# A change to a kernel

A Trainium2 kernel in Tile. Each change is traced through the code before it is run; then its result is given, and at the end why.

## The inputs

From the reference program:

~~~python
D_MODEL = 1024
BATCH = 1
SEQ = 512
DEPTH = 2
GRID_W = 64
CTX_LEN = 256
CONV_WIDTH = 512
CONV_K = 31
N_HEADS = 8
QK_DIM = 64
V_DIM = 2 * QK_DIM
ATTN_WIDTH = N_HEADS * V_DIM
QK_COLS = N_HEADS * 2 * QK_DIM
D_FF = 4 * D_MODEL
ROPE_BASE = 10000.0
N_FREQ_AXIS = QK_DIM // 4
Q_BLOCK = 128
EPS = 1e-6
CONV_OFF = 0
Q_OFF = CONV_OFF + 2 * CONV_WIDTH
K_OFF = Q_OFF + QK_COLS
V_OFF = K_OFF + QK_COLS
GATE_OFF = V_OFF + ATTN_WIDTH
IN_COLS = GATE_OFF + 2 * D_MODEL
kernel_name = "hybrid_conformer_diffattn_dit_block"
_drawn_inputs = setup_inputs
def setup_inputs(seed: int = 0) -> dict:
    key = jax.random.key(seed)
    ks = jax.random.split(key, 26)
    f = jnp.float32
    nrm = lambda k, shape, s: (jax.random.normal(k, shape, f) * s).astype(f)
    return {
        "x": nrm(ks[0], (BATCH, SEQ, D_MODEL), 1.0),
        "c": nrm(ks[1], (BATCH, D_MODEL), 1.0),
        "ctx": nrm(ks[2], (BATCH, CTX_LEN, D_MODEL), 1.0),
        "c_ctx": nrm(ks[3], (D_MODEL,), 1.0),
        "w_ada": nrm(ks[4], (DEPTH, D_MODEL, 6 * D_MODEL), 0.5 * D_MODEL ** -0.5),
        "b_ada": nrm(ks[5], (DEPTH, 6 * D_MODEL), 0.02),
        "norm1_g": 1.0 + nrm(ks[6], (DEPTH, D_MODEL), 0.02),
        "w_in": nrm(ks[7], (DEPTH, D_MODEL, IN_COLS), D_MODEL ** -0.5),
        "b_gate": nrm(ks[8], (DEPTH, 2 * D_MODEL), 0.02),
        "q_norm_g": 1.0 + nrm(ks[9], (DEPTH, QK_DIM), 0.02),
        "k_norm_g": 1.0 + nrm(ks[10], (DEPTH, QK_DIM), 0.02),
        "lam_q": nrm(ks[11], (DEPTH, 2, QK_DIM), 0.1),
        "lam_k": nrm(ks[12], (DEPTH, 2, QK_DIM), 0.1),
        "attn_norm_g": 1.0 + nrm(ks[13], (DEPTH, V_DIM), 0.02),
        "w_dw": nrm(ks[14], (DEPTH, CONV_K, CONV_WIDTH), CONV_K ** -0.5),
        "b_dw": nrm(ks[15], (DEPTH, CONV_WIDTH), 0.02),
        "conv_ln_g": 1.0 + nrm(ks[16], (DEPTH, CONV_WIDTH), 0.02),
        "conv_ln_b": nrm(ks[17], (DEPTH, CONV_WIDTH), 0.02),
        "w_conv_out": nrm(ks[18], (DEPTH, CONV_WIDTH, D_MODEL), CONV_WIDTH ** -0.5),
        "w_attn_out": nrm(ks[19], (DEPTH, ATTN_WIDTH, D_MODEL), ATTN_WIDTH ** -0.5),
        "w_out": nrm(ks[20], (DEPTH, D_MODEL, D_MODEL), D_MODEL ** -0.5),
        "norm2_g": 1.0 + nrm(ks[21], (DEPTH, D_MODEL), 0.02),
        "w_mlp1": nrm(ks[22], (DEPTH, D_MODEL, D_FF), D_MODEL ** -0.5),
        "w_mlp2": nrm(ks[23], (DEPTH, D_FF, D_MODEL), D_FF ** -0.5),
    }
def setup_inputs(seed=0):
    import zlib
    import numpy as np
    out = dict(_drawn_inputs(seed))
    spreads = {}
    factors = {'norm1_g': 8.0,
     'b_gate': 8.0,
     'q_norm_g': 8.0,
     'k_norm_g': 8.0,
     'lam_q': 6.775,
     'lam_k': 5.47,
     'attn_norm_g': 8.0,
     'b_dw': 8.0,
     'conv_ln_g': 8.0,
     'conv_ln_b': 8.0,
     'norm2_g': 4.277}
    for name, (base, spread) in spreads.items():
        noise = np.random.default_rng([zlib.crc32(name.encode()), seed]).standard_normal(out[name].shape)
        drawn = base * np.exp(spread * noise) if base else spread * noise
        out[name] = __import__('jax').numpy.asarray(drawn.astype(out[name].dtype))
    for name, factor in factors.items():
        out[name] = (out[name] * factor).astype(out[name].dtype)
    return out
~~~

## The kernel

This version passes the check below. Parts that the changes do not touch are left out, as marked.

~~~python
import math
from contextlib import ExitStack
import concourse.bass as bass
import concourse.tile as tile
from concourse import mybir
from concourse._compat import with_exitstack
F32 = mybir.dt.float32
F32R = mybir.dt.float32r
AF = mybir.ActivationFunctionType
ALU = mybir.AluOpType
AX = mybir.AxisListType
P = 128
D = 1024
KT = D // P
SEQ = 512
CTX = 256
NT = SEQ + CTX
NTT = NT // P
DEPTH = 2
H = 8
QK = 64
CW = 512
CT = CW // P
TAPS = 31
PAD = TAPS // 2
FF = 4096
EPS = 1e-6
Q_OFF = 2 * CW
K_OFF = Q_OFF + D
V_OFF = K_OFF + D
G_OFF = V_OFF + D
ZW = PAD + SEQ + PAD + CTX + PAD
ZC = PAD + SEQ + PAD
C_ID, C_ONE, C_SGN, C_COS, C_SIN, C_END = 0, 128, 256, 384, 640, 896
R_BADA, R_N1, R_N2, R_BG, R_BDW, R_LNG, R_LNB, R_ANG, R_C, R_CC, R_END = (
    0, 48, 56, 64, 80, 84, 88, 92, 93, 101, 109)
LAT = slice(0, SEQ)
CTXS = slice(SEQ, NT)
def f32(ap):
    return ap.bitcast(F32)
# ... lines 41 to 47 left out
):
    nc = tc.nc
    PSUM = bass.MemoryType.PSUM
    DRAM = bass.MemoryType.DRAM
    cpool = ctx.enter_context(tc.tile_pool(name="cpool", bufs=1))
    lpool = ctx.enter_context(tc.tile_pool(name="lpool", bufs=2))
    wpool = ctx.enter_context(tc.tile_pool(name="wpool", bufs=2))
    hpool = ctx.enter_context(tc.tile_pool(name="hpool", bufs=1))
    spool = ctx.enter_context(tc.tile_pool(name="spool", bufs=2))
    dpool = ctx.enter_context(tc.tile_pool(name="dpool", bufs=1, space=DRAM))
    psA = ctx.enter_context(tc.tile_pool(name="psA", bufs=2, space=PSUM))
    def mm_tile(name):
        return psA.tile([P, 512], F32, tag="mm", name=name)
    def split(hi, lo, src, lo_eng=None):
        nc.scalar.activation(out=hi, in_=src, func=AF.Copy)
        (lo_eng or nc.vector).tensor_tensor(out=lo, in0=src, in1=f32(hi), op=ALU.subtract)
    def raw_slab(src, name):
        r = state["tp"].tile([P, KT, 256], F32, tag="raw", name=name, bufs=state["nraw"])
        nc.sync.dma_start(r, src)
        return r
    def load_slab(src, name, shape=(KT, 256), lo_eng=None):
        r = state["tp"].tile([P, *shape], F32, tag="raw", name=f"r_{name}", bufs=state["nraw"])
        if isinstance(src, (list, tuple)):
            for dst, s in src:
                nc.sync.dma_start(r[:, :, dst], s)
        else:
            state["load"] = nc.sync.dma_start(r, src)
        hi = wpool.tile([P, *shape], F32R, tag="whi", name=f"h_{name}")
        lo = wpool.tile([P, *shape], F32R, tag="wlo", name=f"l_{name}")
        half = shape[0] // 2
        engs = lo_eng if isinstance(lo_eng, tuple) else (lo_eng, lo_eng)
        for k, eng in zip((slice(0, half), slice(half, shape[0])), engs):
            split(hi[:, k], lo[:, k], r[:, k], eng)
        return hi, lo
    def rows(src, col0, ncols):
        return src[:, col0 : col0 + ncols].rearrange("(k p) n -> p k n", p=P)
    def mm3(ps, st, mv, first, last):
        (sh, sl), (mh, ml) = st, mv
        nc.tensor.matmul(ps, sh, mh, start=first, stop=False)
        nc.tensor.matmul(ps, sh, ml, start=False, stop=False)
        nc.tensor.matmul(ps, sl, mh, start=False, stop=last)
    def fm_block(ps, w, m0, a, toks, nk=KT, lo_last=False):
# ... lines 90 to 101 left out
    cst = cpool.tile([P, C_COS], F32, name="cst")
    nc.sync.dma_start(cst, consts[:, :C_COS])
    ident = cst[:, C_ID : C_ID + P]
    ones = cst[:, C_ONE : C_ONE + P]
    mhalf = cpool.tile([P, 8], F32, name="mhalf")
    nc.gpsimd.memset(mhalf, -0.5)
    xs_d = [dpool.tile([P, KT, NT], F32, name=f"xs_d{i}") for i in range(DEPTH)]
    at_d = [dpool.tile([H, P, NT], F32, name=f"at_d{i}") for i in range(DEPTH)]
    rs_d = [dpool.tile([H, SEQ if i == DEPTH - 1 else NT], F32, name=f"rs_d{i}")
            for i in range(DEPTH)]
    state = {}
    both = nc.vector, nc.gpsimd
    first = {}
    def qk_slab(i, h, lo_eng=None):
        return load_slab([(slice(0, P), rows(w_in[i], Q_OFF + h * P, P)),
                          (slice(P, 256), rows(w_in[i], K_OFF + h * P, P))], f"wqk{i}_{h}",
                         lo_eng=lo_eng)
    def v_slab(i, pr, lo_eng=None):
        return load_slab(rows(w_in[i], V_OFF + 256 * pr, 256), f"wv{i}_{pr}", lo_eng=lo_eng)
    def layer_params(i):
        L = {}
        mi = state["mi"]
        sm = state["tp"].tile([P, 512], F32, tag="t2k", bufs=state["nt"], name=f"sm{i}")
        sm = sm[:, : 2 * P].rearrange("p (a b) -> p a b", a=2)
        nc.sync.dma_start(sm, small[i])
        ps = mi(f"smps{i}")
        for j in range(2):
            nc.tensor.transpose(ps[:, j * P : j * P + P], sm[:, j], ident)
        both = lpool.tile([P, 2, P], F32, tag="cols", name=f"cols{i}")
        nc.vector.tensor_copy(both.rearrange("p a b -> p (a b)"), ps[:, : 2 * P])
        cols = L["cols"] = both[:, 0]
        L["wdc"] = both[:, 1]
        tmp = state["tp"].tile([P, 512], F32, tag="t2k", bufs=state["nt"], name=f"lp{i}")
        gr = lpool.tile([P, 2, QK], F32, tag="gr", name=f"gr{i}", bufs=1)
        nc.sync.dma_start(gr[:, 0, :], q_norm_g[i].partition_broadcast(P))
        nc.sync.dma_start(gr[:, 1, :], k_norm_g[i].partition_broadcast(P))
        nc.vector.tensor_scalar(gr[:, 1, :], gr[:, 1, :], 8.0, None, ALU.mult)
        cs = state["tp"].tile([P, 512], F32, tag="t2k", bufs=state["nt"], name=f"cs{i}")
        nc.sync.dma_start(cs, consts[:, C_COS:C_END])
        cosT = cs[:, :256].rearrange("p (t d) -> p t d", t=4)
        sinT = cs[:, 256:].rearrange("p (t d) -> p t d", t=4)
        tC = lpool.tile([P, 4, 2, QK], F32, tag="tC", name=f"tC{i}", bufs=1)
        tS = lpool.tile([P, 4, 2, QK], F32, tag="tS", name=f"tS{i}", bufs=1)
        hq = QK // 2
        for s in range(2):
            nc.vector.tensor_tensor(
                out=tC[:, :, s, :], in0=cosT,
                in1=gr[:, s, :].unsqueeze(1).to_broadcast([P, 4, QK]), op=ALU.mult)
            for a, b in ((0, hq), (hq, 0)):
                nc.vector.tensor_tensor(
                    out=tS[:, :, s, a : a + hq], in0=sinT[:, :, a : a + hq],
                    in1=gr[:, s, b : b + hq].unsqueeze(1).to_broadcast([P, 4, hq]),
                    op=ALU.mult)
        L["gr"], L["tC"], L["tS"] = gr, tC, tS
        lam_init = 0.8 - 0.6 * math.exp(-0.3 * i)
        lq, lk = tmp[0:2, 2 * QK : 3 * QK], tmp[0:2, 3 * QK : 4 * QK]
        nc.sync.dma_start(lq, lam_q[i])
        nc.sync.dma_start(lk, lam_k[i])
        nc.vector.tensor_tensor(out=lq, in0=lq, in1=lk, op=ALU.mult)
        ls = tmp[0:2, 4 * QK : 4 * QK + 1]
        nc.vector.tensor_reduce(out=ls, in_=lq, axis=AX.X, op=ALU.add)
        nc.scalar.activation(out=ls, in_=ls, func=AF.Exp)
        ps = mi(f"lamps{i}")
        nc.tensor.matmul(ps[:, 0:1], cst[0:2, C_SGN : C_SGN + P], ls, start=True, stop=True)
        nlam = lpool.tile([P, 1], F32, tag="nlam", name=f"nlam{i}")
        nc.vector.tensor_scalar(nlam, ps[:, 0:1], -lam_init, None, ALU.add)
        L["nlam"] = nlam
        ag = lpool.tile([P, 1], F32, tag="ag", name=f"ag{i}")
        nc.vector.tensor_scalar(ag, cols[:, R_ANG : R_ANG + 1], 1.0 - lam_init, None, ALU.mult)
        L["ag"] = ag
        L["ad"] = lpool.tile([P, 2, 48], F32, tag="ad", name=f"ad{i}")
        L["A1"] = lpool.tile([P, 2, KT], F32, tag="A1", name=f"A1{i}")
        L["A2"] = lpool.tile([P, 2, KT], F32, tag="A2", name=f"A2{i}")
        return L
    def ada_slab(i, L, s):
        mi = state["mi"]
        r = raw_slab(rows(w_ada[i], 256 * s, 256), f"ada{i}_{s}")
        ps = mi(f"adaps{i}_{s}")
        for k in range(KT):
            j = k % 4
            nc.tensor.matmul(ps[32 * j : 32 * j + 32, :256], cvec[:, k, :], r[:, k, :],
                             start=k < 4, stop=k >= 4, tile_position=(0, 32 * j))
        if state["nt"] == 3:
            sb = state["tp"].tile([P, 512], F32, tag="t2k", bufs=3, name=f"adasb{i}_{s}")[:, :256]
        else:
            sb = spool.tile([P, 512], F32, tag="dg", name=f"adasb{i}_{s}", bufs=1)[:, :256]
        nc.scalar.activation(out=sb, in_=ps[:, :256], func=AF.Copy)
        pc = ps[:, 256:512]
        for m in range(2):
            nc.tensor.transpose(pc[:, m * P : m * P + P], sb[:, m * P : m * P + P], ident)
        ad = L["ad"][:, :, 2 * s : 2 * s + 2]
        for q in range(2):
            nc.vector.tensor_reduce(
                out=ad[:, q], in_=pc.rearrange("p (m j r) -> p m j r", m=2, j=4)[:, :, :, q],
                axis=AX.X, op=ALU.add)
        nc.vector.tensor_tensor(
            out=ad, in0=ad,
            in1=L["cols"][:, R_BADA + 2 * s : R_BADA + 2 * s + 2].unsqueeze(1)
            .to_broadcast([P, 2, 2]),
            op=ALU.add)
    def ada_gain(L, which, ks=slice(0, KT)):
        par, r0, nm = ((1, R_N1, "A1"), (4, R_N2, "A2"))[which]
        for s in range(2):
            nc.vector.scalar_tensor_tensor(
                out=L[nm][:, s, ks], in0=L["ad"][:, s, par * KT + ks.start : par * KT + ks.stop],
                scalar=1.0, in1=L["cols"][:, r0 + ks.start : r0 + ks.stop],
                op0=ALU.add, op1=ALU.mult)
    def rstd_bcast(colsum, n, scale, name):
        ms = spool.tile([P, 8], F32, tag="ms", name=f"ms_{name}")
        nc.vector.tensor_scalar(ms[:, :n], colsum, scale, EPS, ALU.mult, ALU.add)
        nc.gpsimd.tensor_tensor(out=ms[:, :n], in0=ms[:, :n], in1=mhalf[:, :n], op=ALU.pow)
        dg = spool.tile([P, 4, P], F32, tag="dg", name=f"dg_{name}", bufs=1)
        for t in range(n):
            nc.vector.tensor_scalar(dg[:, t, :], ident, ms[:, t : t + 1], None, ALU.mult)
        return dg
    def bcast(ps, dg, n):
        nc.tensor.matmul(ps[:, : n * P], ones, dg[:, :n, :].rearrange("p t d -> p (t d)"),
                         start=True, stop=True)
    def norm_mod(xt, acc, toks, s, A, sh, hh, hl, name):
        mi = state["mi"]
        n = (toks.stop - toks.start) // P
        W = n * P
        ps = mi(f"nc_{name}")
        for t in range(n):
            lo = toks.start + t * P
            nc.tensor.matmul(ps[:, t : t + 1], acc[:, lo : lo + P], ones[:, 0:1],
                             start=True, stop=True)
        dg = rstd_bcast(ps[:, :n], n, 1.0 / D, name)
        rb = mi(f"nb_{name}")
        bcast(rb, dg, n)
        for k in range(KT):
            u = state["xp"].tile([P, 512], F32, tag="u", bufs=3, name=f"nu_{name}_{k}")
# ... lines 234 to 236 left out
            o = u[:, :W] if k % 2 else hh[:, k, toks]
            nc.scalar.activation(out=o, in_=u[:, :W], func=AF.Identity, bias=sh[:, s, k : k + 1])
            if k % 2:
                split(hh[:, k, toks], hl[:, k, toks], u[:, :W], nc.gpsimd)
            else:
                nc.vector.scalar_tensor_tensor(
                    out=hl[:, k, toks], in0=u[:, :W], scalar=sh[:, s, k : k + 1],
                    in1=f32(hh[:, k, toks]), op0=ALU.add, op1=ALU.subtract)
    def sumsq(acc, xt, k, toks, name):
        if k == 0:
            nc.scalar.activation(out=acc[:, toks], in_=xt[:, k, toks], func=AF.Square)
        else:
            sq = state["xp"].tile([P, 512], F32, tag="u", bufs=3, name=f"nsq_{name}_{k}")
            W = toks.stop - toks.start
            nc.scalar.activation(out=sq[:, :W], in_=xt[:, k, toks], func=AF.Square)
            nc.vector.tensor_tensor(out=acc[:, toks], in0=acc[:, toks], in1=sq[:, :W], op=ALU.add)
    xpool = tc.tile_pool(name="xpool0", bufs=1, side="right", reuse_waits="tile")
    xp = xpool.__enter__()
    mpool = tc.tile_pool(name="mi0", bufs=2, space=PSUM)
    mp = mpool.__enter__()
    state["mi"] = lambda name: mp.tile([P, 512], F32, tag="mi", name=name)
    state["tp"], state["nraw"], state["nt"] = xp, 4, 3
    XN = xp.tile([P, KT, NT], F32, tag="XN", name="XN0")
    X = xp.tile([P, KT, NT], F32, tag="X", name="X0")
    stp_ = tc.tile_pool(name="stage", bufs=4, reuse_waits="tile")
    stp = stp_.__enter__()
    xns = [stp.tile([P, D], F32, tag="xn", name=f"xn{t}", bufs=2) for t in range(NTT)]
    xrs = []
    for t in range(NTT):
        xr = stp.tile([P, D], F32, tag="xr", name=f"xr{t}", bufs=4)
        src = x[0, t * P : t * P + P, :] if t < 4 else ctx_in[0, (t - 4) * P : (t - 3) * P, :]
        nc.sync.dma_start(xr, src)
        xrs.append(xr)
        if t == 1:
            L = layer_params(0)
    w_qk = qk_slab(0, 0, nc.gpsimd)
    def flip(dst, src, t, name):
        for h in range(2):
            ps = mm_tile(f"{name}_{h}")
            for k in range(4):
                nc.tensor.transpose(ps[:, k * P : k * P + P],
                                    src[:, (4 * h + k) * P : (4 * h + k + 1) * P], ident)
            o = dst[:, 4 * h : 4 * h + 4, t * P : t * P + P]
            i_ = ps.rearrange("p (k d) -> p k d", k=4)
            if h == 0:
                nc.scalar.activation(out=o, in_=i_, func=AF.Copy)
            else:
                nc.vector.tensor_copy(o, i_)
    rs = xp.tile([P, 8], F32, name="rs")
    for t in range(NTT):
        xn = xns[t]
        nc.scalar.activation(out=xn, in_=xrs[t], func=AF.Square, accum_out=rs[:, t : t + 1])
        r = rs[:, t : t + 1]
        nc.vector.tensor_scalar(r, r, 1.0 / D, EPS, ALU.mult, ALU.add)
        nc.gpsimd.tensor_tensor(out=r, in0=r, in1=mhalf[:, 0:1], op=ALU.pow)
        nc.vector.tensor_scalar(xn, xrs[t], r, None, ALU.mult)
        flip(X, xrs[t], t, f"xT{t}")
        flip(XN, xn, t, f"nT{t}")
    cvec = cpool.tile([P, KT, 32], F32, name="cvec")
    nc.gpsimd.memset(cvec, 0.0)
    sg = xp.tile([P, 16], F32, name="sg")
    nc.scalar.activation(out=sg, in_=L["cols"][:, R_C : R_C + 16], func=AF.Sigmoid)
    for s in range(2):
        nc.vector.tensor_tensor(
            out=cvec[:, :, s], in0=L["cols"][:, R_C + 8 * s : R_C + 8 * s + 8],
            in1=sg[:, 8 * s : 8 * s + 8], op=ALU.mult)
    hh = hpool.tile([P, KT, NT], F32R, tag="hh", name="h1h_0")
    hl = hpool.tile([P, KT, NT], F32R, tag="hl", name="h1l_0")
    ps_qk = [mm_tile(f"qk0_0_{t}") if t < 2 else
             mp.tile([P, 512], F32, tag="q0", name=f"qk0_0_{t}", bufs=4) for t in range(NTT)]
    def qk_part(k):
        for t in range(NTT):
            ts = slice(t * P, t * P + P)
            mm3(ps_qk[t][:, :256], (hh[:, k, ts], hl[:, k, ts]),
                (w_qk[0][:, k, :], w_qk[1][:, k, :]), k == 0, k == KT - 1)
# ... lines 312 to 332 left out
    def turn_tile(name):
        return mp.tile([P, 512], F32, tag="q0", name=name, bufs=4)
    for i in range(DEPTH):
        last = i == DEPTH - 1
# ... lines 337 to 340 left out
        cols = L["cols"]
        wi = w_in[i]
        qpool = tc.tile_pool(name=f"qpool{i}", bufs=2, side="right", reuse_waits="tile")
        qp = qpool.__enter__()
        apool = tc.tile_pool(name=f"apool{i}", bufs=2, reuse_waits="tile")
        ap = apool.__enter__()
        state["tp"], state["nraw"] = ap, 1
        def tp_tile(name):
            return pX.tile([P, 512], F32, tag="tp", name=name)
        def hst(k, t):
            s = slice(t * P, t * P + P)
            return hh[:, k, s], hl[:, k, s]
        zt = [None] * CT
        Z = None
        conv_w = {}
        CONV_NEXT = {("a", 0): ("a", 1), ("a", 1): ("g", 0), ("g", 0): ("g", 1)}
        def conv_load(part, s):
            return load_slab(rows(wi, (CW if part == "g" else 0) + 256 * s, 256), f"wc{part}{i}_{s}")
        def conv_a(s):
            nonlocal Z
            if Z is None:
                Z = qp.tile([P, CT, ZC if last else ZW], F32, tag="qk", name=f"z{i}")
# ... lines 363 to 365 left out
            for m in range(2):
                cc = 2 * s + m
                z = zt[cc] = Z[:, cc]
                for g in groups:
                    W = g.stop - g.start
# ... lines 371 to 377 left out
        def conv_g(s):
            w = conv_w.pop(("g", s), None) or conv_load("g", s)
            for m in range(2):
                cc = 2 * s + m
                for g in groups:
                    W = g.stop - g.start
# ... lines 384 to 386 left out
                    sgt = ap.tile([P, 768], F32, tag="e0", name=f"sg{i}_{cc}_{g.start}", bufs=2)
# ... lines 388 to 393 left out
        wg = {}
        def gate_slab(half, s, lo_eng=None):
            wg[half, s] = load_slab(rows(wi, G_OFF + half * D + 256 * s, 256),
                                    f"wg{i}_{half}_{s}", lo_eng=lo_eng)
        def conv_g1_ahead():
            g = conv_g(1)
            yield next(g)
            gate_slab(1, 0, nc.gpsimd)
            yield from g
            gate_slab(1, 1)
        sqs = [ap.tile([P, 4, QK + 1], F32, tag=f"sqe{n}", name=f"sqe{i}_{n}", bufs=1) for n in range(2)]
# ... lines 405 to 409 left out
        def qk_head(h):
            pre = first.pop("ps") if h == 0 else []
            w = first.pop("w") if h == 0 else qk_slab(i, h, both)
            QA = qp.tile([P, 4 * NT + 2 * nv], F32R, tag="qk", name=f"qk{i}_{h}")
            QH = QA[:, : 4 * NT].rearrange("p (g d) -> p g d", g=4)
            QL = QA[:, 4 * NT :].rearrange("p (g d) -> p g d", g=2)
            R = ap.tile([P, NTT, 4], F32, tag="rqk", name=f"rqk{i}_{h}")
            QKt[h] = QH, QL
            def project(t):
# ... lines 419 to 422 left out
                rw = ap.tile([P, 4, QK], F32, tag="rw", name=f"rw{i}_{h}_{t}", bufs=4)
# ... lines 424 to 432 left out
                d = ap.tile([P, 4, 2, QK], F32, tag="dup", name=f"dup{i}_{h}_{t}", bufs=3)
                if t < 4:
                    a = ap.tile([P, 4, QK], F32, tag="sc", name=f"ra{i}_{h}_{t}", bufs=4)
                    b = ap.tile([P, 4, QK], F32, tag="sc", name=f"rb{i}_{h}_{t}", bufs=4)
# ... lines 437 to 469 left out
            def ctx_keys():
                ps = mm_tile(f"kc{i}_{h}")
                fm_block(ps[:, :CTX], w, P, lambda k: (hh[:, k], hl[:, k]), CTXS)
                kc = ap.tile([P, 4, QK], F32, tag="sc", name=f"kc{i}_{h}", bufs=4)
                kc = kc.rearrange("p g d -> p (g d)")
                nc.scalar.activation(out=kc, in_=ps[:, :CTX], func=AF.Copy)
                return kc
            def ctx_norm(kc):
# ... lines 478 to 480 left out
                rw = ap.tile([P, 4, QK], F32, tag="rw", name=f"rwc{i}_{h}", bufs=4)
# ... lines 482 to 490 left out
                d = ap.tile([P, 4, 2, QK], F32, tag="dup", name=f"dupc{i}_{h}", bufs=3)
# ... lines 492 to 496 left out
            def ctx_turn(d):
                tp = mm_tile(f"kcD{i}_{h}")
                for g in range(4):
                    nc.tensor.transpose(tp[:, g * P : g * P + P],
                                        d[:, g].rearrange("p a d -> p (a d)"), ident)
                tpv = tp.rearrange("p (j m d) -> p m j d", j=2, m=2)
                o = QH[:, 2:4, CTXS].rearrange("p m (j d) -> p m j d", j=2)
                nc.scalar.activation(out=o, in_=tpv, func=AF.Copy)
                nc.vector.tensor_tensor(out=o[QK:], in0=tpv[QK:], in1=f32(o[QK:]),
                                        op=ALU.subtract)
# ... lines 507 to 526 left out
        def with_late(gen):
            old, late[:] = list(late), []
            for c_ in gen:
                yield c_
                if old:
                    old.pop(0)()
                    yield 0.5
            for f_ in old:
                f_()
                yield 0.5
        def v_pair(pr):
            w = first.pop("v") if pr == 0 and "v" in first else v_slab(i, pr, both)
            vh, vl = (ap.tile([P, NTT, 256], F32R, tag=tg, name=f"{tg}{i}_{pr}")
# ... lines 540 to 549 left out
        def attend(h):
            QH, QL = QKt[h]
            vh, vl = Vt[h]
            U = {}
            def scores(t):
# ... lines 555 to 558 left out
                if j == 0:
                    ng = 2 if lat else 1
                    U[u] = dict(
                        nk=nk, kb=kb, gw=nk // ng,
                        wT=[[ap.tile([P, 3, 256], F32R, tag=tg, name=f"{tg}{i}_{h}_{u}_{g}",
                                     bufs=3) for tg in ("wth", "wtl")] for g in range(ng)],
                        es2=ap.tile([P, 2], F32, tag="es2", name=f"es2{i}_{h}_{u}"))
# ... lines 566 to 568 left out
                st = ap.tile([P, 8], F32, tag="st", name=f"st{nm}", bufs=4)
                for m in range(2):
                    S = pS.tile([P, 768], F32, tag="S", name=f"S{nm}_{m}")
# ... lines 572 to 582 left out
                    e = ap.tile([P, 768], F32, tag=f"e{m}", name=f"e{m}{nm}", bufs=2 - m)
# ... lines 584 to 597 left out
            def turn(t):
                u, j = t // 2, t % 2
                wt, gw = W.pop(t), U[u]["gw"]
                js = slice(j * P, j * P + P)
                for g, (th, tl) in enumerate(U[u]["wT"]):
                    tp = tp_tile(f"wT{i}_{h}_{t}_{g}")
                    for q in range(gw):
                        kk = g * gw + q
                        nc.tensor.transpose(tp[:, q * P : q * P + P],
                                            wt[:, kk * P : kk * P + P], ident)
                    split(th[:, :gw, js], tl[:, :gw, js],
                          tp[:, : gw * P].rearrange("p (q d) -> p q d", q=gw))
            def values(u):
                d = U[u]
                nk, kb, gw = d["nk"], d["kb"], d["gw"]
                av = pX.tile([P, 512], F32, tag="av", name=f"av{i}_{h}_{u}")
# ... lines 614 to 618 left out
                sq = ap.tile([P, 256], F32, tag="osq", name=f"osq{i}_{h}_{u}", bufs=1)
                nc.scalar.activation(out=sq, in_=av[:, :256], func=AF.Square)
                uo = ap.tile([P, 256], F32, tag="uo", name=f"uo{i}_{h}_{u}")
# ... lines 622 to 624 left out
            def finish(u):
                d = U.pop(u)
                pc = d["av"][:, 256:258]
                for j in range(2):
                    nc.tensor.matmul(pc[:, j : j + 1], d["sq"][:, j * P : j * P + P],
                                     ones[:, 0:1], start=True, stop=True)
                r = rsall[:, h * qt_n + 2 * u : h * qt_n + 2 * u + 2]
                for j in range(2):
                    nc.scalar.activation(out=r[:, j : j + 1], in_=pc[:, j : j + 1],
                                         func=AF.Identity, scale=1.0 / P,
                                         bias=d["es2"][:, j : j + 1])
                nc.gpsimd.tensor_tensor(out=r, in0=r, in1=mhalf[:, :2], op=ALU.pow)
            alone = h == H - 1
            W = {}
# ... lines 639 to 656 left out
        rsall = spool.tile([P, H * qt_n], F32, tag="rsall", name=f"rsall{i}", bufs=1)
        def spill_rstd():
            n = H * qt_n
            ps = mm_tile(f"rsT{i}")
            nc.tensor.transpose(ps[:n, :P], rsall, ident)
            row = spool.tile([P, 4, P], F32, tag="dg", name=f"rst{i}", bufs=1)[:, 0]
            nc.vector.tensor_copy(row[:n], ps[:n, :P])
            nc.sync.dma_start(rs_d[i].rearrange("h (t p) -> (h t) p", p=P), row[:n])
            yield 0.5
        def drain(gen):
            for _ in gen:
                pass
        def chain_(*gens):
            for g in gens:
                yield from g
        def with_carry(gen):
            old, carry[:] = list(carry), []
            for n, cst_ in enumerate(gen):
                yield cst_
                for _ in range(2):
                    if old:
                        c_, f_, a_ = old.pop(0)
                        f_(a_)
                        yield c_
            for c_, f_, a_ in old:
                f_(a_)
                yield c_
        def rest_of(steps):
            for c_, f_, a_ in steps:
                f_(a_)
                yield c_ + 2.0
        def merge(main, fill, ratio):
            due = 0.0
            for cst_ in main:
                due += cst_ * ratio
                while fill is not None and due > 0:
                    try:
                        due -= next(fill)
                    except StopIteration:
                        fill = None
            if fill is not None:
                drain(fill)
        def part(gen, n):
            for _ in range(n):
                c_ = next(gen, None)
                if c_ is None:
                    return
                yield c_
# ... lines 705 to 729 left out
        pspool = tc.tile_pool(name=f"psS{i}", bufs=2, space=PSUM, reuse_waits="tile")
        pS = pspool.__enter__()
        psx = tc.tile_pool(name=f"psX{i}", bufs=1, space=PSUM, reuse_waits="tile")
# ... lines 733 to 762 left out
        gpool = tc.tile_pool(name=f"gpool{i}", bufs=1, reuse_waits="tile")
        gp = gpool.__enter__()
        state["tp"], state["nraw"], state["nt"] = gp, 2, 4
        mcp = tc.tile_pool(name=f"psC{i}", bufs=2, space=PSUM, reuse_waits="tile")
        mc = mcp.__enter__()
        mip = tc.tile_pool(name=f"psM{i}", bufs=4, space=PSUM, reuse_waits="tile")
        mi_ = mip.__enter__()
        state["mi"] = lambda name: mi_.tile([P, 512], F32, tag="mi", name=name)
        def ps_for(g, name):
            if g.start:
                return mc.tile([P, 512], F32, tag="mc", name=name)
            return mm_tile(name)
        def g3(name, dt=F32):
            return gp.tile([P, NT], dt, tag="g3", name=name, bufs=16)
        wdc = L["wdc"]
        CV = nv if last else SEQ + PAD + CTX
        CA = qp.tile([P, CT, CV], F32, tag="qk", name=f"cacc{i}")
# ... lines 780 to 795 left out
        def some_taps(n):
            for _ in range(n):
                next(tap, None)
        branch = [(h, g) for g in groups for h in range(0, H, 512 // (g.stop - g.start))]
        ready = []
        def branch_load(h, g):
            W = g.stop - g.start
            per = 512 // W
            r = gp.tile([P, 512], F32, tag="t2k", bufs=4,
                        name=f"ar{i}_{h}_{g.start}").rearrange("p (h d) -> p h d", h=per)
            nc.sync.dma_start(r, at_d[i][h : h + per, :, g].rearrange("h p d -> p h d"))
            rb = gp.tile([P, 512], F32, tag="ar", bufs=3, name=f"arb{i}_{h}_{g.start}")
# ... lines 808 to 814 left out
        for half, lst in ((1, ga), (0, gc)):
            for s in range(4):
# ... lines 817 to 822 left out
                for m in range(2):
# ... lines 824 to 826 left out
                    for g in groups:
                        W = g.stop - g.start
# ... lines 829 to 837 left out
        CH = qp.tile([P, CT, nv], F32R, tag="qk", name=f"ch{i}")
        def layer_norm():
            bank, vs = {}, {}
            for a0, W, t0 in cgr:
                mu = bank[t0] = state["mi"](f"ln{i}_{t0}")
                tot = gp.tile([P, 512], F32, tag="ar", bufs=3, name=f"tot{i}_{t0}")[:, :W]
# ... lines 844 to 848 left out
                v = vs[t0] = gp.tile([P, 512], F32, tag="t2k", bufs=4, name=f"vs{i}_{t0}")
                for cc in range(CT):
# ... lines 851 to 855 left out
                    else:
                        sq = gp.tile([P, 512], F32, tag="ar", bufs=3, name=f"csq{i}_{t0}_{cc}")
# ... lines 858 to 862 left out
            for a0, W, t0 in cgr:
# ... lines 864 to 867 left out
                dg[t0] = rstd_bcast(pc[:, :n], n, 1.0 / CW, f"cv{i}_{t0}")
            yield
            for a0, W, t0 in cgr:
                rb = bank[t0]
                bcast(rb, dg[t0], W // P)
                for cc in range(CT):
                    dd = ca[cc][:, a0 : a0 + W]
                    g_c = cols[:, R_LNG + cc : R_LNG + cc + 1]
                    b_c = cols[:, R_LNB + cc : R_LNB + cc + 1]
                    nc.vector.scalar_tensor_tensor(out=dd, in0=dd, scalar=g_c, in1=rb[:, :W],
                                                   op0=ALU.mult, op1=ALU.mult)
                    sgt = gp.tile([P, 512], F32, tag="ar", bufs=3, name=f"cs{i}_{t0}_{cc}")
                    nc.scalar.activation(out=sgt[:, :W], in_=dd, func=AF.Sigmoid, bias=b_c)
                    nc.vector.scalar_tensor_tensor(out=dd, in0=dd, scalar=b_c, in1=sgt[:, :W],
                                                   op0=ALU.add, op1=ALU.mult)
                    nc.scalar.activation(out=CH[:, cc, t0 : t0 + W], in_=dd, func=AF.Copy)
        ah, al = hh, hl
        while branch:
            if not ready:
                branch_load(*branch[0])
            (h, g), r = branch.pop(0), ready.pop(0)
            split(ah[:, h : h + r.shape[1], g], al[:, h : h + r.shape[1], g], r)
        for s in range(4):
            w = load_slab(rows(w_attn_out[i], 256 * s, 256), f"wao{i}_{s}")
            if not state.get("ada_done"):
                ada_slab(i, L, 16 + s)
            for g in groups:
                W = g.stop - g.start
# ... lines 896 to 903 left out
            if s == last:
                drain(tap)
                ln = layer_norm()
            if s >= last:
                next(ln, None)
        CL = hpool.tile([P, KT, NT], F32R, tag="hl", name=f"cl{i}")
        for cc in range(CT):
# ... lines 911 to 914 left out
        for s in range(2):
            w = load_slab(w_conv_out[i][:, 512 * s : 512 * s + 512]
                          .rearrange("(k p) n -> p k n", p=P), f"wco{i}_{s}", shape=(CT, 512))
            if not state.get("ada_done"):
                ada_slab(i, L, 20 + 2 * s)
                ada_slab(i, L, 21 + 2 * s)
            for m in range(4):
                mb = 4 * s + m
                for g in groups:
                    W = g.stop - g.start
# ... lines 925 to 930 left out
                for g in groups:
                    rr[g.start] = gp.tile([P, 512], F32, tag="ar", bufs=3,
                                          name=f"mr{i}_{mb}_{g.start}")[:, : g.stop - g.start]
                    nc.vector.tensor_tensor(out=rr[g.start], in0=ga[mb][:, g], in1=gc[mb][:, g],
                                            op=ALU.add)
                mh[mb] = g3(f"mh{i}_{mb}", F32R)
                ml[mb] = g3(f"ml{i}_{mb}", F32R)
                for g in groups:
                    split(mh[mb][:, g], ml[mb][:, g], rr[g.start])
        qpool.__exit__(None, None, None)
        if not state.get("ada_done"):
            ada_gain(L, 1)
        gate1 = L["ad"][:, :, 2 * KT : 3 * KT]
        sh2 = L["ad"][:, :, 3 * KT : 4 * KT]
        gate2 = L["ad"][:, :, 5 * KT : 6 * KT]
        xpool = tc.tile_pool(name=f"xpool{i + 1}", bufs=1, side="right", reuse_waits="tile")
        xp = xpool.__enter__()
        X = xp.tile([P, KT, NT], F32, tag="X", name=f"X{i + 1}")
        acc = xp.tile([P, NT], F32, tag="acc", name=f"acc{i}_2")
        state["xp"] = xp
        for k in range(KT):
            nc.sync.dma_start(X[:, k, :nv], xs_d[i][:, k, :nv])
        def residual(mb, g, ps, gate):
            W = g.stop - g.start
            s = int(g.start >= SEQ)
            nc.vector.scalar_tensor_tensor(
                out=X[:, mb, g], in0=ps[:, :W], scalar=gate[:, s, mb : mb + 1], in1=X[:, mb, g],
                op0=ALU.mult, op1=ALU.add)
        def out_block(w, s, g, m, hidden, gate, nm, stats):
            mb = 2 * s + m
            W = g.stop - g.start
            ps = ps_for(g, f"{nm}_{mb}_{g.start}")
            fm_block(ps[:, :W], w, m * P, hidden, g)
            residual(mb, g, ps, gate)
            if stats:
                sumsq(acc, X, mb, g, f"s{nm}_{g.start}")
        def out_slabs(load, hidden, gate, nm, norm=None, after=None, ahead=()):
            for s in range(2 if norm else 4):
                w = load(s)
                for g in halves if norm else groups:
                    for m in range(2):
                        out_block(w, s, g, m, hidden, gate, nm, norm)
                if after:
                    after(s)
            if norm:
                ws = {s: load(s) for s in (2, 3)}
                for g in halves:
                    for s in (2, 3):
                        for m in range(2):
                            out_block(ws[s], s, g, m, hidden, gate, nm, norm)
                        if g is halves[-1]:
                            if s - 2 < len(ahead):
                                ahead[s - 2]()
                    norm(g)
                if after:
                    after(2)
                    after(3)
        h2h = hpool.tile([P, KT, NT], F32R, tag="hh", name=f"h2h{i}")
        h2l = hpool.tile([P, KT, NT], F32R, tag="hl", name=f"h2l{i}")
        def norm2(g):
            norm_mod(X, acc, g, int(g.start >= SEQ), L["A2"], sh2, h2h, h2l, f"n2_{i}_{g.start}")
        w1 = {}
        def mlp1_slab(cch, s):
            w1[cch, s] = load_slab(rows(w_mlp1[i], 1024 * cch + 256 * s, 256),
                                   f"w1_{i}_{cch}_{s}", lo_eng=nc.gpsimd if not last and cch + s < 2 else None)
        out_slabs(lambda s: load_slab(rows(w_out[i], 256 * s, 256), f"wo{i}_{s}"),
                  lambda k: (mh[k], ml[k]), gate1, f"o{i}", norm2, None,
                  (lambda: mlp1_slab(0, 0), lambda: mlp1_slab(0, 1)))
        if not last:
            Ln = layer_params(i + 1)
            acc = xp.tile([P, NT], F32, tag="acc", name=f"acc{i}_3")
            ada_todo = list(range(24))
            hh = hpool.tile([P, KT, NT], F32R, tag="hh", name=f"h1h_{i + 1}")
            hl = hpool.tile([P, KT, NT], F32R, tag="hl", name=f"h1l_{i + 1}")
        for cch in range(4):
            fh, fl = [None] * KT, [None] * KT
            def hidden(w, mb, m, g):
                W = g.stop - g.start
                ps = ps_for(g, f"f{i}_{cch}_{mb}_{g.start}")
                fm_block(ps[:, :W], w, m * P, lambda k: (h2h[:, k], h2l[:, k]), g)
                r = gp.tile([P, 512], F32, tag="ar", bufs=3, name=f"fr{i}_{cch}_{mb}_{g.start}")
                nc.scalar.activation(out=r[:, :W], in_=ps[:, :W], func=AF.Relu)
                nc.scalar.activation(out=fh[mb][:, g], in_=r[:, :W], func=AF.Square)
                nc.gpsimd.tensor_tensor(out=r[:, :W], in0=r[:, :W], in1=r[:, :W], op=ALU.mult)
                nc.vector.tensor_tensor(out=fl[mb][:, g], in0=r[:, :W], in1=f32(fh[mb][:, g]),
                                        op=ALU.subtract)
            for mb in range(KT):
                fh[mb] = g3(f"fh{i}_{cch}_{mb}", F32R)
                fl[mb] = g3(f"fl{i}_{cch}_{mb}", F32R)
            for s0 in ((0, 2), (2, 3), (3, 4)) if cch == 0 else ((n, n + 1) for n in range(4)):
                for s in range(*s0):
                    if (cch, s) not in w1:
                        mlp1_slab(cch, s)
                ws = {s: w1.pop((cch, s)) for s in range(*s0)}
                for g in halves if cch == 0 and s0[0] == 0 else groups:
                    for s in range(*s0):
                        for m in range(2):
                            hidden(ws[s], 2 * s + m, m, g)
                if not last and ada_todo:
                    for _ in range(*s0):
                        ada_slab(i + 1, Ln, ada_todo.pop(0))
            fin = cch == 3
            if fin and not last:
                ada_gain(Ln, 0)
            def norm1(g):
                if g is CTXS:
                    qk_start()
                norm_mod(X, acc, g, int(g.start >= SEQ), Ln["A1"], Ln["ad"][:, :, 0:KT], hh, hl,
                         f"n1_{i + 1}_{g.start}")
            def qk_start():
                w = first["w"]
                ps = first["ps"] = [(mm_tile if t < 2 else state["mi"])(f"qk{i + 1}_0_{t}")
                                    for t in range(4)]
                for k in range(KT):
                    for t in range(4):
                        ts = slice(t * P, t * P + P)
                        mm3(ps[t][:, :256], (hh[:, k, ts], hl[:, k, ts]),
                            (w[0][:, k, :], w[1][:, k, :]), k == 0, k == KT - 1)
            def after(s):
                if not last and ada_todo:
                    ada_slab(i + 1, Ln, ada_todo.pop(0))
                if fin and not last:
                    nc.sync.dma_start(xs_d[i + 1][:, 2 * s : 2 * s + 2, :],
                                      X[:, 2 * s : 2 * s + 2, :])
                if fin and last:
                    for t in range(4):
                        ps = state["mi"](f"oT{s}_{t}")
                        for m in range(2):
                            nc.tensor.transpose(ps[:, m * P : m * P + P],
                                                X[:, 2 * s + m, t * P : t * P + P], ident)
                        ot = gp.tile([P, 512], F32, tag="t2k", bufs=4, name=f"ot{s}_{t}")
                        if t % 2:
                            nc.scalar.activation(out=ot[:, :256], in_=ps[:, :256], func=AF.Copy)
                        else:
                            nc.vector.tensor_copy(ot[:, :256], ps[:, :256])
                        nc.sync.dma_start(out[0, t * P : t * P + P, 256 * s : 256 * s + 256],
                                          ot[:, :256])
            out_slabs(
                lambda s: load_slab(
                    w_mlp2[i][1024 * cch : 1024 * cch + 1024, 256 * s : 256 * s + 256]
                    .rearrange("(k p) n -> p k n", p=P), f"w2_{i}_{cch}_{s}", lo_eng=None if last else both),
                lambda k: (fh[k], fl[k]), gate2, f"r{i}_{cch}",
                norm1 if fin and not last else None, after,
                (lambda: first.update(w=qk_slab(i + 1, 0, nc.gpsimd)),
                 lambda: first.update(v=v_slab(i + 1, 0, nc.gpsimd))) if fin and not last else ())
        if not last:
            while ada_todo:
                ada_slab(i + 1, Ln, ada_todo.pop(0))
            state["ada_done"] = True
            ada_gain(Ln, 1)
            L = Ln
        for pl in (gpool, xpool):
            pl.__exit__(None, None, None)
        early, turn_tile = (mip, mcp), state["mi"]
    for pl in early:
        pl.__exit__(None, None, None)
_INS = ['x', 'c', 'ctx', 'c_ctx', 'w_ada', 'b_ada', 'norm1_g', 'w_in', 'b_gate', 'q_norm_g',
        'k_norm_g', 'lam_q', 'lam_k', 'attn_norm_g', 'w_dw', 'b_dw', 'conv_ln_g', 'conv_ln_b',
        'w_conv_out', 'w_attn_out', 'w_out', 'norm2_g', 'w_mlp1', 'w_mlp2']
_OUTS = [((1, SEQ, D), 'float32')]
def _constants():
# ... lines 1092 to 1100 left out
    col = (n % 64).astype(np.float32)
    ang = np.concatenate([row[:, None] * inv, col[:, None] * inv], axis=1).astype(np.float32)
    cs, sn = np.cos(ang).astype(np.float32), np.sin(ang).astype(np.float32)
    for t in range(4):
        r = slice(t * P, t * P + P)
        a[:, C_COS + 64 * t : C_COS + 64 * t + 64] = np.concatenate([cs[r], cs[r]], axis=1)
        a[:, C_SIN + 64 * t : C_SIN + 64 * t + 64] = np.concatenate([-sn[r], sn[r]], axis=1)
    a[0, C_SGN : C_SGN + P] = -1.0
    a[1, C_SGN : C_SGN + P] = 1.0
    return a
def _small(g):
    import numpy as np
    a = np.zeros((DEPTH, P, 2, P), np.float32)
    for i in range(DEPTH):
        for r, v in ((R_BADA, g["b_ada"][i]), (R_N1, g["norm1_g"][i]), (R_N2, g["norm2_g"][i]),
                     (R_BG, g["b_gate"][i]), (R_BDW, g["b_dw"][i]), (R_LNG, g["conv_ln_g"][i]),
                     (R_LNB, g["conv_ln_b"][i]), (R_ANG, g["attn_norm_g"][i]),
                     (R_C, g["c"][0]), (R_CC, g["c_ctx"])):
            rows = v.reshape(-1, P)
            a[i, r : r + len(rows), 0] = rows
        a[i, : TAPS * CT, 1] = g["w_dw"][i].reshape(TAPS * CT, P)
    return a
def kernel(**inputs):
    import numpy as _np
# ... lines 1125 to 1133 left out
    for name, a in given.items():
        arrays[f"in_{name}_dram"] = a
        args.append(nc.dram_tensor(f"in_{name}_dram", a.shape, _mybir.dt.from_np(a.dtype), kind="ExternalInput").ap())
    for i, (shape, dtype) in enumerate(_OUTS):
        dt = _mybir.dt.from_np(_np.dtype(dtype))
        args.append(nc.dram_tensor(f"out_{i}_dram", shape, dt, kind="ExternalOutput").ap())
# ... lines 1140 to 1142 left out
    got = tuple(r.results[0][f"out_{i}_dram"] for i in range(len(_OUTS)))
    return got[0]
~~~

## The check

Each version is built for the chip and then run in the instruction-level simulator with its race detector on. The run must end, and the outputs must be finite and agree with the reference within bounds. A version can fail by a data race, a semaphore race, a deadlock, NaN or inf, wrong values, a read of memory that it has not written, or a refusal by the build. The simulator fills memory that was never written with NaN and refuses most reads of bytes that still belong to an earlier tile. Tile gives a tile its slot at its first write; tiles of one tag take their slots in the order in which the code first writes them, while other ready work may be reordered; a deadlock over slots is found when the kernel is built.

## Change 1, to the kernel above

~~~diff
--- before.py
+++ after.py
@@ -199,6 +199,42 @@
             in1=L["cols"][:, R_BADA + 2 * s : R_BADA + 2 * s + 2].unsqueeze(1)
             .to_broadcast([P, 2, 2]),
             op=ALU.add)
+    def ada_rows(i, L):
+        def load(n):
+            r = state["rp"].tile([P, KT // 2, 256], F32, tag="araw", bufs=1, name=f"ar{i}_{n}")
+            nc.sync.dma_start(r, rows(w_ada[i], 256 * (n // 2), 256)[:, 4 * (n % 2) : 4 * (n % 2) + 4])
+            return r
+        r = load(0)
+        for n in range(48):
+            s = n // 2
+            if n % 2 == 0:
+                a = state["tp"].tile([P, 512], F32, tag="t2k", bufs=state["nt"], name=f"adaac{i}_{s}")
+                a = a.rearrange("p (q n) -> p q n", q=2)
+            for j in range(4):
+                k = 4 * (n % 2) + j
+                for q in range(2):
+                    if k == 0:
+                        nc.scalar.activation(out=a[:, q], in_=r[:, j], func=AF.Copy,
+                                             scale=cvec[:, k, q : q + 1])
+                    else:
+                        nc.vector.scalar_tensor_tensor(
+                            out=a[:, q], in0=r[:, j], scalar=cvec[:, k, q : q + 1], in1=a[:, q],
+                            op0=ALU.mult, op1=ALU.add)
+            if n < 47:
+                r = load(n + 1)
+            yield
+            if n % 2:
+                ps = state["mi"](f"adaps{i}_{s}")
+                for m in range(4):
+                    nc.tensor.transpose(ps[:, m * P : m * P + P],
+                                        a[:, m // 2, m % 2 * P : m % 2 * P + P], ident)
+                ad = L["ad"][:, :, 2 * s : 2 * s + 2]
+                nc.vector.tensor_reduce(out=ad, in_=ps.rearrange("p (q m k) -> p q m k", q=2, m=2),
+                                        axis=AX.X, op=ALU.add)
+                nc.vector.tensor_tensor(
+                    out=ad, in0=ad,
+                    in1=L["cols"][:, R_BADA + 2 * s : R_BADA + 2 * s + 2].unsqueeze(1)
+                    .to_broadcast([P, 2, 2]), op=ALU.add)
     def ada_gain(L, which, ks=slice(0, KT)):
         par, r0, nm = ((1, R_N1, "A1"), (4, R_N2, "A2"))[which]
         for s in range(2):
@@ -964,12 +1000,14 @@
             residual(mb, g, ps, gate)
             if stats:
                 sumsq(acc, X, mb, g, f"s{nm}_{g.start}")
-        def out_slabs(load, hidden, gate, nm, norm=None, after=None, ahead=()):
+        def out_slabs(load, hidden, gate, nm, norm=None, after=None, ahead=(), tick=None):
             for s in range(2 if norm else 4):
                 w = load(s)
                 for g in halves if norm else groups:
                     for m in range(2):
                         out_block(w, s, g, m, hidden, gate, nm, norm)
+                        if tick and g is LAT:
+                            tick()
                 if after:
                     after(s)
             if norm:
@@ -992,14 +1030,19 @@
         w1 = {}
         def mlp1_slab(cch, s):
             w1[cch, s] = load_slab(rows(w_mlp1[i], 1024 * cch + 256 * s, 256),
-                                   f"w1_{i}_{cch}_{s}", lo_eng=nc.gpsimd if not last and cch + s < 2 else None)
+                                   f"w1_{i}_{cch}_{s}", lo_eng=None if last else nc.gpsimd)
         out_slabs(lambda s: load_slab(rows(w_out[i], 256 * s, 256), f"wo{i}_{s}"),
                   lambda k: (mh[k], ml[k]), gate1, f"o{i}", norm2, None,
                   (lambda: mlp1_slab(0, 0), lambda: mlp1_slab(0, 1)))
         if not last:
             Ln = layer_params(i + 1)
             acc = xp.tile([P, NT], F32, tag="acc", name=f"acc{i}_3")
-            ada_todo = list(range(24))
+            rpool = tc.tile_pool(name="araw", bufs=1, reuse_waits="tile")
+            state["rp"] = rpool.__enter__()
+            ada_todo = ada_rows(i + 1, Ln)
+        def ada_step():
+            if not last:
+                next(ada_todo, None)
             hh = hpool.tile([P, KT, NT], F32R, tag="hh", name=f"h1h_{i + 1}")
             hl = hpool.tile([P, KT, NT], F32R, tag="hl", name=f"h1l_{i + 1}")
         for cch in range(4):
@@ -1011,7 +1054,7 @@
                 r = gp.tile([P, 512], F32, tag="ar", bufs=3, name=f"fr{i}_{cch}_{mb}_{g.start}")
                 nc.scalar.activation(out=r[:, :W], in_=ps[:, :W], func=AF.Relu)
                 nc.scalar.activation(out=fh[mb][:, g], in_=r[:, :W], func=AF.Square)
-                nc.gpsimd.tensor_tensor(out=r[:, :W], in0=r[:, :W], in1=r[:, :W], op=ALU.mult)
+                nc.scalar.activation(out=r[:, :W], in_=r[:, :W], func=AF.Square)
                 nc.vector.tensor_tensor(out=fl[mb][:, g], in0=r[:, :W], in1=f32(fh[mb][:, g]),
                                         op=ALU.subtract)
             for mb in range(KT):
@@ -1026,11 +1069,11 @@
                     for s in range(*s0):
                         for m in range(2):
                             hidden(ws[s], 2 * s + m, m, g)
-                if not last and ada_todo:
-                    for _ in range(*s0):
-                        ada_slab(i + 1, Ln, ada_todo.pop(0))
+                            if g is LAT and (s, m) != (3, 1):
+                                ada_step()
             fin = cch == 3
             if fin and not last:
+                drain(ada_todo)
                 ada_gain(Ln, 0)
             def norm1(g):
                 if g is CTXS:
@@ -1047,8 +1090,6 @@
                         mm3(ps[t][:, :256], (hh[:, k, ts], hl[:, k, ts]),
                             (w[0][:, k, :], w[1][:, k, :]), k == 0, k == KT - 1)
             def after(s):
-                if not last and ada_todo:
-                    ada_slab(i + 1, Ln, ada_todo.pop(0))
                 if fin and not last:
                     nc.sync.dma_start(xs_d[i + 1][:, 2 * s : 2 * s + 2, :],
                                       X[:, 2 * s : 2 * s + 2, :])
@@ -1068,14 +1109,13 @@
             out_slabs(
                 lambda s: load_slab(
                     w_mlp2[i][1024 * cch : 1024 * cch + 1024, 256 * s : 256 * s + 256]
-                    .rearrange("(k p) n -> p k n", p=P), f"w2_{i}_{cch}_{s}", lo_eng=None if last else both),
+                    .rearrange("(k p) n -> p k n", p=P), f"w2_{i}_{cch}_{s}", lo_eng=None if last else nc.gpsimd),
                 lambda k: (fh[k], fl[k]), gate2, f"r{i}_{cch}",
-                norm1 if fin and not last else None, after,
+                norm1 if fin and not last else None, after, tick=ada_step, ahead=
                 (lambda: first.update(w=qk_slab(i + 1, 0, nc.gpsimd)),
                  lambda: first.update(v=v_slab(i + 1, 0, nc.gpsimd))) if fin and not last else ())
         if not last:
-            while ada_todo:
-                ada_slab(i + 1, Ln, ada_todo.pop(0))
+            rpool.__exit__(None, None, None)
             state["ada_done"] = True
             ada_gain(Ln, 1)
             L = Ln
~~~

### Trace

1. Hunks in order.
 - `ada_rows` is new: a generator with tile `araw` [P,4,256] (bufs=1, pool `state["rp"]`), a `t2k` accumulator, one `mi` bank per s, and writes to `L["ad"]`.
 - `out_slabs` gains `tick`, called after each LAT block.
 - `mlp1_slab` sends every low half to gpsimd in layer 0.
 - The block after `layer_params(i + 1)` opens pool `araw`, makes the generator and inserts `def ada_step():`. The two lines for `hh` and `hl` follow it.
 - `hidden` squares `r` on ScalarE instead of GpSimd.
 - The slab loops call `ada_step()` instead of `ada_slab`, and a `drain(ada_todo)` comes before `ada_gain(Ln, 0)`.
 - `after` loses its slab, `w2` low halves move to gpsimd, `tick=ada_step, ahead=` are passed, and `rpool` is closed.

2. `ada_rows` arithmetic, by hand. n=0: s=0, `a` is [P,2,256], and k runs 0..3. For k=0 ScalarE writes `a[:, q]` in full for q=0 and 1. For k=1..3 VectorE adds `r[:, j]*cvec` to it. n=1 covers k=4..7 of the same `a`. Middle, n=24: s=12, columns 3072..3327, rows k=0..3. Last, n=47: s=23, no further load, a yield, then the transposes. After the second half, `a` holds one partial sum per partition p. The four transposes put a[:, q, 128m:128m+128] at PSUM columns (2q+m)*128, 2 KiB in all, one bank. The view "p (q m k)" with q=2, m=2 leaves k=128. The reduce over k therefore gives the sum over partitions, shape [P,2,2], equal to `ad`. Nothing accumulates in PSUM across the transposes, so clearing the bank's bits is harmless. The arithmetic closes.

3. `cvec[:, k, q : q + 1]` is a [P,1] SBUF scalar written for q=0,1 before layer 0. It is legal as the scale of an ACTIVATE and as a VectorE pointer scalar.

4. Does the single `araw` slot lock up? `load(n + 1)` is traced after the four j products of n, so the DMA's first write waits only for accesses already written down. No later access of the old `r` exists, because `r` is rebound. It closes. The `a` tile is held over two yields while `t2k` has 4 slots. `layer_params` takes three tiles, all of whose uses are finished before the first step. It closes.

5. Number of steps. At cch 1..3, `hidden` gives 8 LAT calls less (3,1), so 7; at cch 0 its slabs 0 and 1 loop over `halves`, so it gives 3. `out_slabs` gives 8 for cch 0..2. Before the drain at cch=3: 3 + 3*7 + 3*8 = 48. The generator needs 49 `next` calls (48 yields plus the tail). All of `ad` is complete before `ada_gain(Ln, 0)`, and the drain secures it. This assumes that `groups` holds the LAT object and `halves` does not; their lines are left out, and the drain covers a shortfall.

6. Space, in bytes per partition from printed tags. cpool 1536+32+1024 = 2592. lpool 2048+512+2048+2048+16+768+256 = 7696. wpool 32768. hpool 49152. spool 64+2048+192 = 2304. gpool 16384+8192+6144+49152 = 79872. xpool 24576+3072+6144 = 33792. The sum is 208176, and with `araw` 4096 it is 212272. The Trainium skill's SBUF page gives about 208 KiB usable, about 212,800. About 550 bytes remain. Padding the small tags adds roughly a hundred. It appears to fit, though left-out lines could hold further tags.

7. Pool order: `rpool` is opened after `gpool`, `mcp` and `mip`, and closed before `gpool` and `xpool`. It nests on its side.

8. `hidden`: `r` is squared in place on ScalarE after `fh` was written from `r`, and then VectorE reads `r`. Elementwise in place with one source is sound, and Tile orders the VectorE read. The GpSimd `split` halves touch only SBUF (`r`, `hi`, `lo`), so the ban on PSUM is respected.

9. Now the inserted function. The text after the change reads:
 `def ada_step():`
 `    if not last:`
 `        next(ada_todo, None)`
 `    hh = hpool.tile(... name=f"h1h_{i + 1}")`
 `    hl = hpool.tile(... name=f"h1l_{i + 1}")`
 The two unchanged lines stand at 12 columns. Formerly this was the body of `if not last:`; now the nearest header at 8 columns is `def ada_step():`. There is no `nonlocal`. So are `hh` and `hl` still rebound in the kernel function? No: they are locals of `ada_step`, made anew at each call and dropped unwritten. An unwritten tile takes no slot, so those extra tiles occupy nothing.

10. Which tiles do `norm1` and `qk_start` then see? Their `hh, hl` come from the enclosing function. The printed assignment there is `hh = hpool.tile(... name="h1h_0")`, with `h1l_0` for `hl`. `ah, al = hh, hl` only aliases them. So at cch=3 of layer 0, `norm_mod(..., hh, hl, ...)` writes h1h_0 and h1l_0, and `qk_start` reads them. In layer 1 `hst`, `ctx_keys` and the branch split use them again.

11. Slots of hpool, bufs=1. Tag "hh" in order of first write: h1h_0 (before layer 0), then `h2h0` in `norm2`. Tag "hl": h1l_0, then `cl0`, then `h2l0`. A tile's release depends on all its accessors. Before the change the last accesses of h1h_0 were the attention-output products of layer 0, before `norm2` first writes `h2h0`. Now the accessors include the writes in `norm1` and the reads in layer 1.

12. Following the wait: `h2h0`'s first write needs the only "hh" slot, held by h1h_0. h1h_0 is released only after `norm1` has written it and layer 1 has read it. `norm1` reads X after the residual of every `w2` block of its own group `g`. Those blocks read `fh`/`fl`, which `hidden` computes from `h2h[:, k], h2l[:, k]`. So `norm1` waits for h2h0, and h2h0 waits for `norm1`. The same cycle exists in "hl", where `cl0` waits for h1l_0 and `norm1`, which writes h1l_0, depends on `cl0` through the mix. No reordering breaks it, because every link is a data dependency or the one slot.

13. Could the build instead put the old tile aside and go on, giving a stale read? By the release rule the slot stays with h1h_0 until its last accessor, so the overlap does not arise. The scheduler finds no instruction able to proceed.

14. Weighing: the ada arithmetic, the step count, the `araw` slot and the space hold. The misplaced `hh`/`hl` lines create a certain slot cycle in hpool for layer 0. It would be found when the kernel is built, before any value is computed. The forecast is a deadlock.

Verdict before the run: it deadlocks (chance of passing: 3 in 100).

### Result

The version deadlocked.

~~~text
DeadlockException: Deadlock detected!
Tile cl0_8039 (needed by I-8040, InstTensorTensor from kernel.py::948) is waiting for a slot of tag 'hl' of pool 'hpool' (bufs=1); all of that tag's slots are held by h1l_0_335.
Tile yc0_2_0_8168 (needed by I-8169, InstMatmult from kernel.py::93) is waiting for a slot of tag 'mm' of pool 'psA' (bufs=2); all of that tag's slots are held by yc0_0_0_8092, yc0_1_0_8130.
Tile yc0_2_512_8182 (needed by I-8183, InstMatmult from kernel.py::93) is waiting for a slot of tag 'mc' of pool 'psC0' (bufs=2); all of that tag's slots are held by yc0_0_512_8106, yc0_1_512_8144.
Tile r_wo0_2_8816 (needed by I-8817, InstDMACopy from kernel.py::74) is waiting for a slot of tag 'raw' of pool 'gpool0' (bufs=2); all of that tag's slots are held by r_wo0_0_8458, r_wo0_1_8634.
Tile h_wo0_0_8460 (needed by I-8462, InstActivation from kernel.py::62) is waiting for a slot of tag 'whi' of pool 'wpool' (bufs=2); all of that tag's slots are held by h_wco0_0_8050, h_wco0_1_8246.
If the tiles on a line above must be live at the same time, raise bufs= for their tag or give some of them another tag.
  line 1180, in kernel: with _tile.TileContext(nc, schedule_with_timeline_sim=True) as tc:
~~~

## Trying a fix

Steps 9 to 12 found this fault: the first line's tile `cl0` waits for tag `hl` (bufs=1), held by `h1l_0`, because `def ada_step():` captured both rebinding lines. This repair returns `hh` and `hl` to the `if not last:` body, ahead of that function.

~~~diff
--- before.py
+++ after.py
@@ -1041,9 +1041,9 @@
             state["rp"] = rpool.__enter__()
             ada_todo = ada_rows(i + 1, Ln)
+            hh = hpool.tile([P, KT, NT], F32R, tag="hh", name=f"h1h_{i + 1}")
+            hl = hpool.tile([P, KT, NT], F32R, tag="hl", name=f"h1l_{i + 1}")
         def ada_step():
             if not last:
                 next(ada_todo, None)
-            hh = hpool.tile([P, KT, NT], F32R, tag="hh", name=f"h1h_{i + 1}")
-            hl = hpool.tile([P, KT, NT], F32R, tag="hl", name=f"h1l_{i + 1}")
         for cch in range(4):
             fh, fl = [None] * KT, [None] * KT
~~~

With the rebinding restored, `norm1` and `qk_start` use `h1h_1` and `h1l_1`, so `h1l_0` can be released to `cl0` and `h1h_0` to `h2h0`. The patch adds no tile. The space is tight on paper: 212272 bytes plus padding leaves about 450 of about 212,800, with tags in left-out lines not counted. The single `araw` slot and the step count close on paper, so a pass is likely. Chance of passing: 82 in 100.

The patched version passed the check.

The pass confirms that returning both lines to `if not last:` frees the slots, and that space, `araw` and the drain hold for this check. It does not confirm the forecast's figure of about 450 spare bytes, since tags in left-out lines are not counted; the patched version was not run on a chip. The patch cures the fault, adds no order beyond the change's own and gives up no part of it. The two lines need not stand ahead of `ada_step`: with the `def` moved above `if not last:` instead, they would also stay in that block.

## Why change 1 failed

The deciding rule is Tile's: a tile is released only after all its accessors, and with `bufs=1` the next tile of the tag waits for that release. Before the change, both `hpool.tile` lines ran once in the kernel function, after `layer_params(i + 1)`. The closures `norm1` and `qk_start` therefore found new tiles, and layer 0's old ones gained no later accessor.

On a chip. The build stops while the instructions are being ordered, so no program exists and nothing reaches a chip.

The trace in hindsight. The verdict was right. Step 9 decided it, by reading which header now owns the two `hpool.tile` lines, and steps 11 and 12 turned that into the slot cycle. The message names only the `hl` half; the `hh` half does not show, because `cl0` stops the work before `h2h0` is reached.

Step 5 left the unseen `halves` and `groups` to the drain, and step 6 left room for unseen tags. The patched version keeps `ada_rows`, the `araw` pool and the drain, and its pass settles those doubts for the check, though it prints neither a step count nor a space total. Step 1 is too wide in one point: `tick()` is called only in the first loop of `out_slabs`, not in the loop over slabs 2 and 3 that runs when `norm` is given. The count in step 5 does not use that loop.

To carry over. When a diff inserts a `def` or another block header above unchanged indented lines, check which block now owns them. If they rebound a name to a new tile, follow which tile later code writes or reads, and whether its tag still has a slot for the next tile.
